# A change to a kernel

A Trainium2 kernel in raw Bass. Each change is traced through the code before it is run; then its result is given, and at the end why.

## The inputs

From the reference program:

~~~python
D_MODEL = 1024
BATCH = 1
SEQ = 1024
DEPTH = 1
CHUNK = 64
N_MIXERS = 2
N_FOX = (DEPTH + N_MIXERS - 1) // N_MIXERS
N_S5 = DEPTH // N_MIXERS
FOX_HEADS = 16
FOX_HEAD_DIM = 64
FOX_WIDTH = FOX_HEADS * FOX_HEAD_DIM
Q_BLOCK = 128
FORGET_BIAS_INIT = 2.0
S5_WIDTH = D_MODEL
S5_GROUP = 16
S5_GROUPS = S5_WIDTH // S5_GROUP
S5_STATE = 64
DT_MIN = 1e-3
DT_MAX = 1e-1
PLE_DIM = 256
RMS_EPS = 1e-6
NEG_INF = -1e30
kernel_name = "fox_s5_interleaved_sandwich_ple"
~~~

The reference program's inputs, by name, type and shape:

~~~text
x: float32 [1, 1024, 1024]
p: float32 [1, 1, 1024, 256]
ln_pre: float32 [1, 1024]
ln_post: float32 [1, 1024]
fox_w_in: float32 [1, 1024, 4112]
fox_b_f: float32 [1, 16]
fox_w_out: float32 [1, 1024, 1024]
s5_w_in: float32 [0, 1024, 2048]
s5_lambda_re: float32 [0, 64, 64]
s5_lambda_im: float32 [0, 64, 64]
s5_log_dt: float32 [0, 64]
s5_b_re: float32 [0, 64, 64, 16]
s5_b_im: float32 [0, 64, 64, 16]
s5_c_re: float32 [0, 64, 16, 64]
s5_c_im: float32 [0, 64, 16, 64]
s5_d: float32 [0, 1024]
s5_w_glu: float32 [0, 1024, 1024]
s5_b_glu: float32 [0, 1024]
s5_w_out: float32 [0, 1024, 1024]
ple_w_proj: float32 [1, 256, 1024]
ple_w_gate: float32 [1, 1024, 1024]
ple_b_gate: float32 [1, 1024]
~~~

## The kernel

This version passes the check below. Parts that the changes do not touch are left out, as marked.

~~~python
from contextlib import ExitStack
import numpy as np
import concourse.bass as bass
from concourse import mybir
from concourse.alu_op_type import AluOpType as ALU
F32 = mybir.dt.float32
F32R = mybir.dt.float32r
BF16 = mybir.dt.bfloat16
ACT = mybir.ActivationFunctionType
P = 128
D = 1024
T = 1024
KT = D // P
TT = T // P
HEADS = 16
HD = 64
# ... lines 17 to 22 stand in the diff
NEG = -1e30
BIG = 3e38
HALF = 512
GW = 256
GROUPS = T // GW
UNITS = 2 * GROUPS
SCALE = HD ** -0.5
MMS = 3
W_HALF = (0, 1, 0)
M_HALF = (0, 0, 1)
BLOCK = KT * MMS
HT = TT // 2
QK_BLOCKS = 4
AHEAD = 2
# ... lines 37 to 42 stand in the diff
CHUNKS = [(g, r, c) for g in range(GROUPS) for r in range(2) for c in range(g + 1)]
NCH = len(CHUNKS)
LAG = CHUNKS.index((GROUPS - 1, 0, 0))
def chunks_until(g, r):
    return CHUNKS.index((g, r, g)) + 1
FILL = (6, 8, 10, 12, 12, 12, 12, 24)
FILL_TO = [sum(FILL[:j + 1]) for j in range(TT)]
FIRST_TO = BLOCK
def step_order(first=False):
# ... lines 52 to 56 left out
    def fill(until):
        nonlocal filled
        while filled < until:
            m1 = min(until, (filled // BLOCK + 1) * BLOCK)
            order.append(("fill", filled, m1))
            filled = m1
            if filled % BLOCK == 0:
                order.append(("block", filled // BLOCK - 1))
    if first:
        fill(BLOCK // 2)
    for j in range(TT):
# ... lines 68 to 74 left out
        if j % 2 == 0 and mine:
            fill(share(1))
            order.append(("turn", *mine[0]))
        order += [("take", j, 1), ("exp", j, 0)]
        if j % 2:
            order.append(("scale", j - 1))
        for q, chunk in enumerate(mine):
# ... lines 82 to 85 left out
            fill(share(q + 2))
# ... lines 87 to 89 left out
        fill(until)
        if j % 2:
            order.append(("scale", j))
    return order
TAIL = [("turn", 0, LAG)] + [x for n in range(LAG, NCH) for x in
        ([("turn", 0, n + 1)] if n + 1 < NCH else []) +
        [("fill", (n - LAG) * 2 * BLOCK // (NCH - LAG), (n + 1 - LAG) * 2 * BLOCK // (NCH - LAG)), ("weigh", 0, n)]]
# ... lines 97 to 103 left out
def build(nc, x_t, wv, w_all, w_ple, p_t, f_bias, vectors, scratch, out_t):
    with ExitStack() as ctx:
        def sb(name, shape, dt):
            return ctx.enter_context(nc.sbuf_tensor(name, shape, dt))
        def sem(name):
            return ctx.enter_context(nc.semaphore(name))
# ... lines 110 to 116 left out
        vo = sb("vo", [P, PAIRS, T], F32)
# ... lines 118 to 124 left out
        fl = sb("fl", [P, TT, HEADS], F32)
        vecs = sb("vecs", [P, 3, KT], F32)
        bf = sb("bf", [HEADS, 1], F32)
        col = sb("col", [P, 4, TT], F32)
# ... lines 129 to 132 left out
        ps = ctx.enter_context(nc.psum_tensor("ps", [P, 8, HALF], F32))
        SB, TB, OB, PB = 0, 4, 6, 7
        BLOCK_BANK, FB = (0, 1, 4, 5), 2
        g_pre_sb, g_post_sb, b_gate_sb = (vecs[:, i, :] for i in range(3))
        wv_raw = [lp[:, i * KT * VC:(i + 1) * KT * VC].rearrange("p (k n) -> p k n", k=KT) for i in range(2)]
        x_sum = [cb[:, 0, :], cb[:, 1, :], lp[:, 2 * KT * VC:2 * KT * VC + T]]
        square = [cb[:, 1, :], wraw[:, 1, :]]
        wv_sp = qk[:].rearrange("p a b t -> p (a b t)")[:, 0:KT * 2 * VC].rearrange("p (k h n) -> p k h n", k=KT, h=2)
# ... lines 141 to 143 left out
        work = [lp[:, i * HALF:(i + 1) * HALF] for i in range(2)]
        x_res = [lp[:, (2 + i) * HALF:(3 + i) * HALF] for i in range(4)]
# ... lines 146 to 152 left out
        def o_tile(c, n):
            return vo[:, bass.ds(c, 1), half(n)].rearrange("p o n -> p (o n)")
        def f32(ap):
            return ap.bitcast(F32)
        def banks(bank, n=2):
            return ps[:, bank:bank + n, :].rearrange("p b n -> p (b n)")
# ... lines 159 to 161 left out
        x_in = [sem(f"x_in{k}") for k in range(KT)]
        wv0_in = [sem(f"wv0_in{i}") for i in range(KT // 2)]
        w_in = [sem(f"w_in{i}") for i in range(2)]
        wv_in = [sem(f"wv_in{i}") for i in range(2)]
        x_res_in = [sem(f"x_res_in{i}") for i in range(4)]
        ple_in = [sem(f"ple_in{i}") for i in range(2)]
        out_done = [sem(f"out_done{i}") for i in range(2)]
        p_in = [sem(f"p_in{i}") for i in range(PK)]
# ... lines 170 to 177 stand in the diff
            "logits_ready", "logits_set", "probs_set", "sums_inverted", "probs_scaled"))
        (turned, pt_hi, pt_lo, pv_done, o_copied, o_added, vs_hi, vs_lo) = map(sem, (
            "turned", "pt_hi", "pt_lo", "pv_done", "o_copied", "o_added", "vs_hi", "vs_lo"))
        (unit_ready, z_joined, z_sig, z_mul, oz_set, oz_hi, oz_lo, p_hi, p_lo) = map(sem, (
            "unit_ready", "z_joined", "z_sig", "z_mul", "oz_set", "oz_hi", "oz_lo", "p_hi", "p_lo"))
        (y_set, sq_set, sq_added, sum_ready, x1_scaled, x1_set, x1_hi, x1_lo) = map(sem, (
            "y_set", "sq_set", "sq_added", "sum_ready", "x1_scaled", "x1_set", "x1_hi", "x1_lo"))
        (ple_hi, ple_lo, ple_ready, g_sig, g_mul, g_add) = map(sem, (
            "ple_hi", "ple_lo", "ple_ready", "g_sig", "g_mul", "g_add"))
        act_passed, dve_passed, pool_passed = map(sem, ("act_passed", "dve_passed", "pool_passed"))
        block = ctx.enter_context(nc.Block())
        def later(c, n=0):
            return n > 0 or not (isinstance(c, int) and c < 2)
        def units(eng, unit, c0=0, c1=KT):
            with eng.Fori(c0 // 2, c1 // 2) as i:
                for par in range(2):
                    unit(i * 2 + par, par)
# ... lines 195 to 197 left out
        def _(sp):
            def load_w(u, par, back=0):
                if not isinstance(u, int) or u >= 2:
                    sp.wait_ge(w_lo, u - 1)
                sp.dma_start(wraw[:, par, :], w_all[bass.ds(u - back, 1), :, :].rearrange("o p n -> p (o n)")).then_inc(w_in[par], 16)
            def load_gates(pr):
                for r in range(2):
                    sp.dma_start(cb[:, r, :], scratch[bass.ds(pr * 2 + r, 1), :].to_broadcast([P, T])).then_inc(cb_in, 16)
            def load_wv0(kk):
                k = slice(2 * kk, 2 * kk + 2)
                sp.dma_start(wv_raw[0][:, k, :], wv[0, :, k, :]).then_inc(wv0_in[kk], 16)
            sp.dma_start(vecs[:], vectors).then_inc(vecs_in, 16)
            for k in range(KT):
                sp.dma_start(vo[:, k, :], x_t[k, :, :]).then_inc(x_in[k], 16)
                if k % 2 == 0:
                    load_wv0(k // 2)
            sp.dma_start(bf[:], f_bias).then_inc(bf_in, 16)
            sp.dma_start(wv_raw[1], wv[1, :, :, :]).then_inc(wv_in[1], 16)
            load_w(0, 0)
            for c in range(2, QUADS):
                sp.wait_ge(wv_lo, (c - 1) * KT // 2)
                sp.dma_start(wv_raw[c % 2], wv[c, :, :, :]).then_inc(wv_in[c % 2], 16)
            sp.wait_ge(squares_added, KT - 1)
            load_w(1, 1)
            load_w(2, 0)
            sp.wait_ge(gate_dve, 6)
            sp.dma_start(scratch, gate_work[0]).then_inc(gates_out, 16)
            sp.wait_ge(gates_out, 16)
            sp.wait_ge(x_lo, 2 * KT)
            load_gates(0)
            load_w(3, 1)
            with sp.Fori(0, PAIRS - 1) as pr:
                load_w(pr * 2 + 4, 0)
                load_w(pr * 2 + 5, 1)
                sp.wait_ge(logits_set, (pr + 1) * 2 * TT)
                load_gates(pr + 1)
            load_w(U0, 0)
            load_w(U0 + 1, 1)
            sp.wait_ge(logits_set, PAIRS * 2 * TT)
            for k in range(PK):
                sp.dma_start(cb[:, k, :], p_t[k, :, :]).then_inc(p_in[k], 16)
            def load_units(v0, v1, back):
                units(sp, lambda v, par: load_w(v + U0, par, back), v0, v1)
            def load_ple(c, n, par):
                if later(c, n):
                    sp.wait_ge(ple_lo, n * KT + c - 1)
                sp.dma_start(ple_raw[par], w_ple[bass.ds(c, 1), :, :].rearrange("o p n -> p (o n)")).then_inc(ple_in[par], 16)
            def load_x(e):
                if e >= 4:
                    sp.wait_ge(x1_set, e - 3)
# ... lines 248 to 254 stand in the diff
            load_ple(1, 0, 1)
            load_units(V_Y + KT, V_G, ZU + KT)
            for i in range(4):
                load_w(U0 + V_G + i, i % 2, ZU + KT)
                for e in (2 * i + 4, 2 * i + 5):
                    load_x(e)
                if i < 2:
                    load_ple(i + 2, 0, i)
            def store(c, n, par):
                sp.wait_ge(g_add, n * KT + c + 1)
                sp.dma_start(out_t[bass.ds(c, 1), :, half(n)].rearrange("o p n -> p (o n)"), work[par]).then_inc(out_done[par], 16)
            def g_unit(c, n, par):
                load_w(c + (U0 + V_G + n * KT + 4), par, ZU + (n + 1) * KT)
                load_ple(c + 4, n, par)
                store(c, n, par)
            units(sp, lambda c, par: g_unit(c, 0, par), 0, KT - 4)
            for c in range(KT - 4, KT):
                load_w(c + U0 + V_G + 4, c % 2, ZU + 2 * KT)
# ... lines 273 to 277 left out
            units(sp, lambda c, par: g_unit(c, 1, par), 0, KT - 4)
            units(sp, lambda c, par: store(c, 1, par), KT - 4)
            for par in range(2):
                sp.wait_ge(out_done[par], KT * 16)
        @block.gpsimd
        def _(pool):
# ... lines 284 to 286 left out
            nc.gpsimd.affine_select(out=ident[:], in_=zeros[:], compare_op=ALU.not_equal, fill=1.0, base=0,
                                    pattern=[[-1, P]], channel_multiplier=1).then_inc(const_set, 1)
            nc.gpsimd.affine_select(out=mask16[:], in_=zeros[:], compare_op=ALU.is_ge, fill=NEG, base=0,
# ... lines 290 to 292 left out
            for k in range(1, KT):
                pool.wait_ge(squares, k + 1)
                if k >= 2:
                    pool.wait_ge(squares_added, k - 1)
                nc.gpsimd.tensor_tensor(sq_sum, sq_sum, square[k % 2], ALU.add).then_inc(squares_added, 1)
            def w_split(u, par):
                pool.wait_ge(w_hi, u + 1)
                nc.gpsimd.tensor_tensor(wsp[:, par, 1, :], wraw[:, par, :], f32(wsp[:, par, 0, :]), ALU.subtract).then_inc(w_lo, 1)
            w_split(0, 0)
            pool.wait_ge(sum_ready, 1)
            for k in range(KT):
                if k < KT - 1:
                    pool.wait_ge(tiles_used, (QUADS - 1) * (KT - 1) + k + 1)
                else:
                    pool.wait_ge(v_ready, QUADS * TT)
# ... lines 308 to 310 left out
            for u in range(1, 3):
                w_split(u, u % 2)
            def v_split(pr, first):
                if not first:
                    pool.wait_ge(o_added, pr * UNITS)
                for i, (t0, t1) in enumerate(((0, 2), (2, TT))):
                    pool.wait_ge(vs_hi, pr * 2 + i + 1)
                    src = vo[:, bass.ds(pr, 1), t0 * P:t1 * P].rearrange("p o (s d) -> p (o s) d", d=HD)
                    v = vs[:, t0:t1, :, :].rearrange("p t r d -> p (t r) d")
                    wait_apart(pool, pool_passed)
                    nc.gpsimd.tensor_tensor(v[:, :, HD:P], src, f32(v[:, :, 0:HD]), ALU.subtract).then_inc(vs_lo, 1)
            def o_add(pr, n, split):
# ... lines 323 to 328 left out
                dst = vo[head, bass.ds(pr, 1), g * GW:(g + 1) * GW].rearrange("p o n -> p (o n)")
                wait_apart(pool, pool_passed)
                nc.gpsimd.tensor_tensor(dst, oc[head, 0, :], oc[head, 1, :], ALU.add).then_inc(o_added, 1)
            def step(pr, first=False):
                for what, *a in step_order(first):
                    if what == "logits":
                        if a[0] == 0:
                            if not first:
                                pool.wait_ge(o_added, pr * UNITS - 2)
                            w_split(pr * 2 + 3, 1)
# ... lines 339 to 342 left out
                        if a[0] == 5:
                            pool.wait_ge(o_added, pr * UNITS + 3)
                            w_split(pr * 2 + 4, 0)
                            split = w_lo, pr * 2 + 5
                    elif what == "weigh":
                        o_add(pr - a[0], a[1], split)
            step(0, first=True)
            with pool.Fori(1, PAIRS) as pr:
                step(pr)
            pool.wait_ge(o_added, PAIRS * UNITS - 2)
            w_split(U0 + 1, 1)
            split = w_lo, U0 + 2
            for what, *a in TAIL:
                if what == "weigh":
                    o_add(PAIRS - 1, a[1], split)
                elif what == "fill" and a[1] == BLOCK:
                    w_split(U0 + 2, 0)
                    split = w_lo, U0 + 3
            pool.wait_ge(o_added, PAIRS * UNITS)
            w_split(U0 + 3, 1)
            def gate_o(c, n, par, item):
# ... lines 364 to 377 stand in the diff
                for h in range(2):
                    pool.wait_ge(x_res_in[(2 * i + h) % 4], (n * KT + 2 * i + h) // 4 * 16 + 16)
                    pool.wait_ge(x1_scaled, n * KT + 2 * i + h + 1)
                    y = vo[:, 2 * i + h, half(n)]
                    nc.gpsimd.tensor_tensor(y, y, x_res[(2 * i + h) % 4], ALU.add).then_inc(x1_set, 1)
            def plain(first):
                return lambda c, par: w_split(c + (U0 + first + 2), par)
            units(pool, plain(V_Y))
            for n in range(2):
                first = V_Y + KT + n * KT
                units(pool, plain(first), 0, KT // 2)
                for i in range(KT // 2):
                    add_x(n, i)
                    w_split(U0 + first + KT // 2 + i + 2, i % 2)
            units(pool, plain(V_G + KT), 0, KT - 2)
        @block.tensor
        def _(pe):
            mm = nc.tensor.matmul
            pe.wait_ge(const_set, 4)
            def v_chunk(c, after=False):
                for k in range(KT):
                    pe.wait_ge(x_lo, k + 1)
                    if k % 2 == 0:
                        pe.wait_ge(wv_lo, c * (KT // 2) + k // 2 + 1)
                    for t in range(TT):
                        if k == 0 and after:
                            pe.wait_ge((v_used_act, v_used_dve)[t % 2], (c - 1) * (TT // 2) + t // 2 + 1)
                        for n in range(MMS):
                            m = mm(ps[:, t, 0:VC], (xh, xl)[M_HALF[n]][:, k, t * P:(t + 1) * P], wv_sp[:, k, W_HALF[n], :],
                                   start=(k == 0 and n == 0), stop=(k == KT - 1 and n == MMS - 1))
                        if k == KT - 1:
                            m.then_inc(v_ready, 1)
                    if k < KT - 1:
                        m.then_inc(tiles_used, 1)
            def spread_rstd(bank, halves):
                for n in range(halves):
                    m = mm(ps[:, bank + n, :], ones[:], diag[:, 4 * n:4 * n + 4, :].rearrange("p t n -> p (t n)"),
                           start=True, stop=True)
                m.then_inc(rstd_spread, 1)
            def sum_squares(bank, at, t0, t1):
                for t in range(t0, t1):
                    m = mm(ps[:, bank, at + t - t0:at + t - t0 + 1], sq_sum[:, t * P:(t + 1) * P], ones[:, 0:1],
# ... lines 420 to 435 stand in the diff
                    last = mm(ps[:, bank, :], wsp[:, par, W_HALF[e], k * P:(k + 1) * P],
                              (xh, xl)[M_HALF[e]][:, k, n * HALF:(n + 1) * HALF], start=(m == 0), stop=(m == BLOCK - 1))
                return last
            def qk_part(pr, f0, f1):
                b, m0 = divmod(f0, BLOCK)
                if m0 == 0:
# ... lines 442 to 445 left out
                if m0 + f1 - f0 == BLOCK:
                    last.then_inc(block_ready, 1)
            for b in range(QK_BLOCKS):
                if b % 2 == 0:
                    pe.wait_ge(w_lo, b // 2 + 1)
                pe.wait_ge((v_used_act, v_used_dve)[b % 2], QUADS * TT // 2 - TT // 2 + BLOCK_BANK[b] // 2 + 1)
                for k in range(KT):
                    if b == 0:
                        pe.wait_ge(x_lo, KT + k + 1)
                    last = project(b // 2, b % 2, k * MMS, (k + 1) * MMS, BLOCK_BANK[b])
                last.then_inc(block_ready, 1)
# ... lines 457 to 462 stand in the diff
            def logits(pr, par, j, first):
                w, nb = key_width(j)
                part = w // nb
                cols = max(part, 2 * P)
                if j == 0:
                    pe.wait_ge(block_lo, (pr + 1) * QK_BLOCKS - 1)
# ... lines 469 to 472 left out
                for e in range(MMS):
                    for b in range(nb):
                        for r in range(2):
                            head = slice(HD * r, HD * r + HD)
                            mm(ps[:, SB + 2 * r + b, 0:cols], qk[head, par, W_HALF[e], j * P:(j + 1) * P],
                               qk[head, par, 2 + M_HALF[e], b * part:b * part + cols],
                               start=(e == 0), stop=(e == MMS - 1 and b < nb - 1), skip_group_check=True)
                for r in range(2):
                    mm(ps[:, SB + 2 * r + nb - 1, part - P:part], ident16[:], mask16[:], start=False, stop=True,
                       skip_group_check=True).then_inc(logits_ready, 1)
            def turn(pr, n):
# ... lines 484 to 486 left out
                if not isinstance(pr, int) or pr * NCH + n >= 2:
                    pe.wait_ge(pt_lo, pr * NCH + n - 1)
                for i in range(2):
                    for q in range(2):
                        key, query = 2 * c + i, 2 * g + q
                        src = zeros[:] if key > query else lp_at(r, query)[:, key * P:(key + 1) * P]
                        m = nc.tensor.transpose(ps[:, TB + n % 2, i * GW + q * P:i * GW + (q + 1) * P], src, ident[:])
                m.then_inc(turned, 1)
            def weigh(pr, n):
                g, r, c = CHUNKS[n]
                if c == 0:
                    if g == 0 and r == 0:
                        pe.wait_ge(vs_lo, pr * 2 + 1)
                    if not (isinstance(pr, int) and pr == 0 and g == 0 and r == 0):
# ... lines 501 to 504 left out
                for i in range(2):
                    for h in range(2):
                        m = mm(ps[:, OB, 0:GW], vs[:, 2 * c + i, r, :], pt[:, n % 2, h, i, :],
                               start=(c == 0 and i == 0 and h == 0), stop=(c == g and i == 1 and h == 1))
                m.then_inc(pv_done, 1)
            def step(pr, par, first=False):
                for what, *a in step_order(first):
                    if what == "logits":
                        logits(pr, par, a[0], first and a[0] == 0)
                    elif what == "turn":
                        turn(pr - a[0], a[1])
                    elif what == "fill":
                        qk_part(pr + 1, a[0], a[1])
                    elif what == "weigh":
                        weigh(pr - a[0], a[1])
            step(0, 0, first=True)
            with pe.Fori(0, (PAIRS - 2) // 2) as i:
# ... lines 522 to 524 left out
            for what, *a in TAIL:
                if what == "turn":
                    turn(PAIRS - 1, a[1])
                elif what == "weigh":
                    weigh(PAIRS - 1, a[1])
                else:
                    if a[0] == 0:
                        pe.wait_ge(logits_set, PAIRS * 2 * TT)
                    v, m0 = divmod(a[0], BLOCK)
                    if m0 == 0:
                        pe.wait_ge(w_lo, U0 + v + 1)
                    m = project(v, 0, m0, m0 + a[1] - a[0], v)
                    if m0 + a[1] - a[0] == BLOCK:
                        m.then_inc(unit_ready, 1)
            def unit(v, par, n, split=None):
                pe.wait_ge(w_lo, v + U0 + 1)
                for k in range(KT):
                    if split is not None:
# ... lines 543 to 554 stand in the diff
                else:
                    pe.wait_ge(z_mul, len(JOINED) + 2 * ZU - 1 + c)
                first = isinstance(c, int) and c == 0
                unit(c + (V_Y + n * KT), par, n, split=oz_lo if first else None)
            def embed(c, par, n):
                pe.wait_ge(ple_lo, c + (n * KT + 1))
                if later(c, n):
                    pe.wait_ge(g_mul, c + (n * KT - 1))
                for m in range(PK * MMS):
                    k, e = divmod(m, MMS)
                    last = mm(ps[:, 2 + par, :], ple_sp[:, par, W_HALF[e], k * P:(k + 1) * P],
                              p_sp[:, M_HALF[e], k, half(n)], start=(m == 0), stop=(m == PK * MMS - 1))
                last.then_inc(ple_ready, 1)
            def g_unit(c, par, n):
# ... lines 569 to 571 left out
                first = isinstance(c, int) and c == 0
                unit(c + (V_G + n * KT), par, n, split=x1_lo if first else None)
            def half_units(unit_, n, norm=None):
                peeled = 2 if norm is None else 4
                for c in range(peeled):
                    unit_(c, c % 2, n)
                    if norm is not None and c == 0:
                        pe.wait_ge(sq_added, (norm + 1) * KT)
                        sum_squares(6, norm * HT, norm * HT, (norm + 1) * HT)
                    if norm is not None and c == 2:
                        pe.wait_ge(diag_set, norm + 2)
                        spread_rstd(7, 1)
                units(pe, lambda c, par: unit_(c, par, n), peeled)
# ... lines 585 to 590 left out
        def _(act):
            A = nc.scalar.activation
            act.wait_ge(vecs_in, 16)
            def wv_split(c, par, kk, c_int):
                if c_int == 0:
                    act.wait_ge(wv0_in[kk], 16)
                elif kk == 0:
# ... lines 598 to 603 left out
                A(wv_sp[:, 2 * kk:2 * kk + 2, 0, :], wv_raw[par][:, 2 * kk:2 * kk + 2, :], ACT.Copy).then_inc(wv_hi, 1)
            for k in range(KT):
                act.wait_ge(x_in[k], 16)
                A(xh[:, k, :], vo[:, k, :], ACT.Copy, scale=g_pre_sb[:, k:k + 1]).then_inc(x_hi, 1)
                if k % 2 == 0:
                    wv_split(0, 0, k // 2, 0)
                if k >= 3:
                    act.wait_ge(squares_added, k - 2)
                A(square[k % 2] if k else sq_sum, vo[:, k, :], ACT.Square).then_inc(squares, 1)
            def root(which, tiles):
                act.wait_ge(col_dve, which * 5 + 1)
                A(col[:, 3, 0:tiles], col[:, 1, 0:tiles], ACT.Ln).then_inc(col_act, 1)
                act.wait_ge(col_act, which * 2 + 1)
                A(col[:, 2, 0:tiles], col[:, 3, 0:tiles], ACT.Exp, scale=-0.5).then_inc(col_act, 1)
            def x_split(k):
                act.wait_ge(x_scaled, k + 1)
                A(xh[:, k, :], x_sum[k % 3], ACT.Copy).then_inc(x_hi, 1)
            def w_split(u, par, before, count):
                act.wait_ge(w_in[par], (u - par + 2) * 8)
# ... lines 623 to 630 stand in the diff
                else:
# ... lines 632 to 646 stand in the diff
            w_split(1, 1, None, 0)
            act.wait_ge(gate_dve, 2)
            A(gate_work[2], gate_work[2], ACT.Exp).then_inc(gate_act, 1)
            act.wait_ge(gate_act, 1)
            A(gate_work[3], gate_work[2], ACT.Ln, bias=1.0).then_inc(gate_act, 1)
            def block_split(pr, par, b, bank):
                act.wait_ge(block_ready, pr * QK_BLOCKS + b + 1)
                A(qk[:, par, 2 * (b // 2), (b % 2) * HALF:(b % 2 + 1) * HALF], ps[:, bank, :], ACT.Copy).then_inc(block_hi, 1)
            for b in range(QK_BLOCKS):
                block_split(0, 0, b, BLOCK_BANK[b])
                if b == 1:
                    w_split(2, 0, block_ready, 2)
            def exp(pr, j, r):
                act.wait_ge(logits_set, pr * 2 * TT + 2 * j + r + 1)
                A(lp_at(r, j), lp_at(r, j), ACT.Exp, scale=-1.0, bias=nmax[:, 2 * j + r:2 * j + r + 1],
                  accum_out=rsum[:, 2 * j + r:2 * j + r + 1]).then_inc(probs_set, 1)
            def turned_hi(pr, n):
                act.wait_ge(turned, pr * NCH + n + 1)
                if not isinstance(pr, int) or pr * NCH + n >= 2:
                    act.wait_ge(pv_done, pr * NCH + n - 1)
                A(pt[:, n % 2, 0, :, :], ps[:, TB + n % 2, :].rearrange("p (i n) -> p i n", i=2), ACT.Copy).then_inc(pt_hi, 1)
            def o_copy(pr, n):
# ... lines 669 to 671 left out
                unit = pr * UNITS + 2 * g + r
                act.wait_ge(pv_done, pr * NCH + n + 1)
                if not isinstance(pr, int) or unit >= 2:
                    act.wait_ge(o_added, unit - 1)
                head = slice(HD * r, HD * r + HD)
                A(oc[head, 0, :], ps[0:HD, OB, 0:GW], ACT.Copy)
                A(oc[head, 1, :], ps[HD:P, OB, 0:GW], ACT.Copy).then_inc(o_copied, 1)
            def v_split(pr, first):
                if not first:
                    act.wait_ge(pv_done, pr * NCH)
                for t0, t1 in ((0, 2), (2, TT)):
                    src = vo[:, bass.ds(pr, 1), t0 * P:t1 * P].rearrange("p o (s d) -> p (o s) d", d=HD)
                    wait_apart(act, act_passed)
                    A(vs[:, t0:t1, :, 0:HD].rearrange("p t r d -> p (t r) d"), src, ACT.Copy).then_inc(vs_hi, 1)
            def step(pr, par, first=False):
                for what, *a in step_order(first):
                    if what == "logits":
                        if a[0] == 0:
                            w_split(pr * 2 + 3, 1, block_ready, (pr + 1) * QK_BLOCKS)
                        if a[0] == 2:
                            v_split(pr, first)
                        if a[0] == 5:
                            w_split(pr * 2 + 4, 0, block_ready, (pr + 1) * QK_BLOCKS + 2)
                    elif what == "exp":
                        exp(pr, *a)
                    elif what == "turn":
                        turned_hi(pr - a[0], a[1])
                    elif what == "block":
                        block_split(pr + 1, 1 - par, a[0], PB)
                    elif what == "weigh":
# ... lines 702 to 707 stand in the diff
                step(i * 2 + 2, 0)
            step(PAIRS - 1, (PAIRS - 1) % 2)
            w_split(U0 + 1, 1, block_ready, (PAIRS + 1) * QK_BLOCKS)
# ... lines 711 to 746 stand in the diff
            for i in range(KT // 2):
                split_pair(0, i, oz_hi)
                z_unit(KT // 2 + i, i % 2, 1)
            act.wait_ge(oz_set, len(JOINED) + 2 * ZU)
            def y_unit(c, par, n):
                unit_weights(c + (V_Y + n * KT), par)
                if later(c, n):
                    act.wait_ge(sq_added, c + (n * KT - 1))
                A(work[par], ps[:, par, :], ACT.Square).then_inc(sq_set, 1)
                wait_apart(act, act_passed)
                A(o_tile(c, n), ps[:, par, :], ACT.Copy, scale=g_post_sb[:, bass.ds(c, 1)]).then_inc(y_set, 1)
            for c in range(2):
                y_unit(c, c, 0)
            units(act, lambda c, par: y_unit(c, par, 0), 2, KT // 2)
# ... lines 761 to 764 left out
            root(1, HT)
            y_unit(1, 1, 1)
            units(act, lambda c, par: y_unit(c, par, 1), 2, KT // 2)
            def ple_split(c, par, n):
# ... lines 769 to 771 left out
                A(ple_sp[:, par, 0, :], ple_raw[par], ACT.Copy).then_inc(ple_hi, 1)
# ... lines 773 to 777 left out
            def g_weights(c, par, n):
                unit_weights(c + (V_G + n * KT), par)
                if isinstance(c, int) and c >= KT - 2:
# ... lines 781 to 783 left out
            def g_unit(c, par, n):
# ... lines 785 to 789 left out
                A(work[par], ps[:, par, :], ACT.Sigmoid,
# ... lines 791 to 795 left out
            root(2, HT)
            g_unit(0, 0, 0)
            g_both(1, 1, 0)
            units(act, lambda c, par: g_both(c, par, 0), 2, KT // 2)
# ... lines 800 to 802 left out
            units(act, lambda c, par: g_both(c, par, 1), 0, KT - 2)
# ... lines 804 to 807 left out
        def _(dve):
            tt, ts, stt = nc.vector.tensor_tensor, nc.vector.tensor_scalar, nc.vector.scalar_tensor_tensor
            def lo(out, whole, hi, done):
                tt(out, whole, f32(hi), ALU.subtract).then_inc(done, 1)
            def factors(which, sums, count):
                n, tiles = which * 5, TT if which == 0 else HT
                mean, factor, work_ = (col[:, i, 0:tiles] for i in (1, 2, 3))
                dve.wait_ge(sum_ready, count)
                ts(mean, sums, 1.0 / D, EPS, ALU.mult, ALU.add).then_inc(col_dve, 1)
                dve.wait_ge(col_act, which * 2 + 2)
                tt(work_, factor, factor, ALU.mult).then_inc(col_dve, 1)
                dve.wait_ge(col_dve, n + 2)
                tt(work_, work_, mean, ALU.mult).then_inc(col_dve, 1)
                dve.wait_ge(col_dve, n + 3)
                ts(work_, work_, -0.5, 1.5, ALU.mult, ALU.add).then_inc(col_dve, 1)
                dve.wait_ge(col_dve, n + 4)
                tt(factor, factor, work_, ALU.mult).then_inc(col_dve, 1)
                dve.wait_ge(col_dve, n + 5)
                dve.wait_ge(const_set, 4)
                tt(diag[:, 0:tiles, :], ident[:, None, :].to_broadcast([P, tiles, P]),
                   factor[:, :, None].to_broadcast([P, tiles, P]), ALU.mult).then_inc(diag_set, 1)
            dve.wait_ge(vecs_in, 16)
            def wv_lo_part(c, kk):
                dve.wait_ge(wv_hi, c * (KT // 2) + kk + 1)
                k = slice(2 * kk, 2 * kk + 2)
                lo(wv_sp[:, k, 1, :], wv_raw[c % 2][:, k, :], wv_sp[:, k, 0, :], wv_lo)
            for k in range(KT):
                dve.wait_ge(x_hi, k + 1)
                stt(out=xl[:, k, :], in0=vo[:, k, :], scalar=g_pre_sb[:, k:k + 1], in1=f32(xh[:, k, :]),
# ... lines 837 to 843 stand in the diff
            def x_rest(k):
# ... lines 845 to 850 stand in the diff
                            x_scale(k)
                        if k:
                            x_rest(k - 1)
                if c + 1 < QUADS:
                    for kk in range(KT // 2 - 1):
                        wv_lo_part(c + 1, kk)
                for t in range(1, TT, 2):
# ... lines 858 to 867 stand in the diff
                if c + 1 < QUADS:
                    wv_lo_part(c + 1, KT // 2 - 1)
            x_rest(KT - 1)
            w0, w1, w2, w3 = gate_work
            dve.wait_ge(bf_in, 16)
            dve.wait_ge(fl_turned, 1)
            ts(w1, ps[0:HEADS, FB:FB + 2, :].rearrange("p b n -> p (b n)"), bf[:], None, ALU.add).then_inc(gate_dve, 1)
            dve.wait_ge(gate_dve, 1)
            stt(out=w2, in0=w1, scalar=-1.0, in1=w1, op0=ALU.mult, op1=ALU.min).then_inc(gate_dve, 1)
            dve.wait_ge(gate_act, 2)
            stt(out=w2, in0=w1, scalar=0.0, in1=w3, op0=ALU.min, op1=ALU.subtract).then_inc(gate_dve, 1)
            nc.vector.memset(w0, 1.0).then_inc(gate_dve, 1)
            dve.wait_ge(gate_dve, 4)
            nc.vector.tensor_tensor_scan(w1, w0, w2, 0.0, ALU.mult, ALU.add).then_inc(gate_dve, 1)
            dve.wait_ge(gate_dve, 5)
            ts(w0, w1, -1.0 / SCALE, None, ALU.mult).then_inc(gate_dve, 1)
            def block_rest(pr, par, b, bank):
                dve.wait_ge(block_hi, pr * QK_BLOCKS + b + 1)
                lo(qk[:, par, 2 * (b // 2) + 1, half(b % 2)], ps[:, bank, :], qk[:, par, 2 * (b // 2), half(b % 2)], block_lo)
            for b in range(QK_BLOCKS):
                block_rest(0, 0, b, BLOCK_BANK[b])
            def take(pr, j, r, first):
# ... lines 890 to 894 left out
                elif not first:
# ... lines 896 to 898 left out
                src = ps[:, SB + 2 * r:SB + 2 * r + nb, 0:w // nb]
                nc.vector.tensor_tensor_reduce(
                    out=lp_at(r, j).rearrange("p (b n) -> p b n", b=nb), in0=src,
                    in1=cb[:, r, 0:w].rearrange("p (b n) -> p b n", b=nb), scale=-SCALE, scalar=BIG,
                    op0=ALU.add, op1=ALU.min, accum_out=nmax[:, 2 * j + r:2 * j + r + 1]).then_inc(logits_set, 1)
            def scale(pr, j):
# ... lines 905 to 908 left out
                for r in range(2):
                    n = 2 * j + r
                    dve.wait_ge(sums_inverted, pr * 2 * TT + n + 1)
                    ts(lp_at(r, j), lp_at(r, j), rinv[:, n:n + 1], None, ALU.mult).then_inc(probs_scaled, 1)
            def turned_lo(pr, n):
                dve.wait_ge(pt_hi, pr * NCH + n + 1)
                lo(pt[:, n % 2, 1, :, :], ps[:, TB + n % 2, :].rearrange("p (i n) -> p i n", i=2), pt[:, n % 2, 0, :, :], pt_lo)
            def step(pr, par, first=False):
                for what, *a in step_order(first):
                    if what == "take":
                        take(pr, *a, first)
                    elif what == "scale":
                        scale(pr, a[0])
                    elif what == "turn":
                        turned_lo(pr - a[0], a[1])
                    elif what == "block":
                        block_rest(pr + 1, 1 - par, a[0], PB)
            step(0, 0, first=True)
            with dve.Fori(0, (PAIRS - 2) // 2) as i:
# ... lines 928 to 945 stand in the diff
            def split_pair(n, i, hi_done, done):
                for k in (2 * i, 2 * i + 1):
# ... lines 948 to 956 stand in the diff
                z_unit(KT // 2 + i, i % 2, 1)
            dve.wait_ge(p_lo, PK)
            def y_unit(c, par, n):
                dve.wait_ge(sq_set, c + (n * KT + 1))
                sums = sq_sum[:, half(n)]
                if isinstance(c, int) and c == 0:
                    nc.vector.tensor_copy(sums, work[par]).then_inc(sq_added, 1)
                else:
                    dve.wait_ge(sq_added, c + n * KT)
                    tt(sums, sums, work[par], ALU.add).then_inc(sq_added, 1)
            def spread_norm(n):
                dve.wait_ge(rstd_spread, n + 2)
                nc.vector.tensor_copy(rstd_y[:, half(n)], ps[:, 7, :]).then_inc(rstd_set, 1)
                dve.wait_ge(rstd_set, n + 2)
            def x1_pair(n, i):
                for k in (2 * i, 2 * i + 1):
                    y = vo[:, k, half(n)]
                    dve.wait_ge(y_set, n * KT + k + 1)
                    tt(y, y, rstd_y[:, half(n)], ALU.mult).then_inc(x1_scaled, 1)
# ... lines 976 to 978 left out
            units(dve, lambda c, par: y_unit(c, par, 0), 2, KT // 2)
# ... lines 980 to 983 left out
            factors(1, ps[:, 6, 0:HT], 2)
# ... lines 985 to 996 left out
            def g_unit(c, par, n, more=True):
                if not more:
                    pass
                elif isinstance(c, int) and c >= KT - 2:
# ... lines 1001 to 1005 left out
                tt(work[par], ps[:, 2 + par, :], work[par], ALU.mult).then_inc(g_mul, 1)
                dve.wait_ge(g_mul, c + (n * KT + 1))
                tt(work[par], work[par], o_tile(c, n), ALU.add).then_inc(g_add, 1)
            factors(2, ps[:, 6, HT:TT], 3)
# ... lines 1010 to 1052 left out
~~~

## The check

Each version is built for the chip and then run in the instruction-level simulator with its race detector on. The run must end, and the outputs must be finite and agree with the reference within bounds. A version can fail by a data race, a semaphore race, a deadlock, NaN or inf, wrong values, a read of memory that it has not written, or a refusal by the build. The simulator fills memory that was never written with NaN and refuses most reads of bytes that still belong to an earlier tile. The race detector takes semaphore waits and drains, with what follows from them, as order. Queue order serves between TensorE's matmuls and transposes, except in the row-tile case below; on another engine it does not order a compute instruction's write after an earlier compute instruction's read, whatever the distance. It also counts as data races, when nothing orders them, two engines on one PSUM bank and 32-partition quadrant, reads included; two matmuls from different row tiles of one tiling mode into one bank and quadrant; and two Pool instructions in which different Q7 cores both read or both write the same 16 partitions, the cores being counted from each operand's start partition. A wait on an engine's compute instruction covers its earlier compute instructions. Most reads of SBUF or PSUM bytes last written under another tensor's name are refused, padding included.

## Change 1, to the kernel above

~~~diff
--- before.py
+++ after.py
@@ -17,6 +17,7 @@
 PAIRS = HEADS // 2
 QUADS = HEADS // 4
 VC = 4 * HD + 4
+RAW = 2
 PLE = 256
 PK = PLE // P
 EPS = 1e-6
@@ -37,6 +38,9 @@
 U0 = 2 * PAIRS + AHEAD
 ZU = KT - AHEAD
 JOINED = [(n, c) for n in range(2) for c in range(AHEAD)]
+JOIN_AT = 2
+def z_item(v):
+    return v if isinstance(v, int) and v < JOIN_AT else v + len(JOINED)
 V_Y = 2 * ZU
 V_G = V_Y + 2 * KT
 V_END = V_G + 2 * KT
@@ -170,8 +174,8 @@
         (vecs_in, bf_in, cb_in, gates_out) = map(sem, ("vecs_in", "bf_in", "cb_in", "gates_out"))
         (zeros_set, const_set, x_hi, x_lo, wv_hi, wv_lo, tiles_used, v_ready, v_used_act, v_used_dve) = map(sem, (
             "zeros_set", "const_set", "x_hi", "x_lo", "wv_hi", "wv_lo", "tiles_used", "v_ready", "v_used_act", "v_used_dve"))
-        (squares, squares_added, col_act, col_dve, diag_set, rstd_spread, rstd_set, fl_turned, gate_act, gate_dve) = map(sem, (
-            "squares", "squares_added", "col_act", "col_dve", "diag_set", "rstd_spread", "rstd_set", "fl_turned", "gate_act", "gate_dve"))
+        (squares, squares_added, raw_scaled, col_act, col_dve, diag_set, rstd_spread, rstd_set, fl_turned, gate_act, gate_dve) = map(sem, (
+            "squares", "squares_added", "raw_scaled", "col_act", "col_dve", "diag_set", "rstd_spread", "rstd_set", "fl_turned", "gate_act", "gate_dve"))
         (w_hi, w_lo, block_ready, block_hi, block_lo, x_summed, x_scaled) = map(sem, (
             "w_hi", "w_lo", "block_ready", "block_hi", "block_lo", "x_summed", "x_scaled"))
         (logits_ready, logits_set, probs_set, sums_inverted, probs_scaled) = map(sem, (
@@ -248,7 +252,7 @@
                 sp.dma_start(x_res[e % 4], x_t[e % KT, :, half(e // KT)]).then_inc(x_res_in[e % 4], 16)
             load_units(2, ZU, 0)
             load_units(ZU, V_Y + KT, ZU)
-            sp.wait_ge(z_mul, len(JOINED))
+            sp.wait_ge(z_mul, JOIN_AT + len(JOINED))
             for e in range(4):
                 load_x(e)
             load_ple(0, 0, 0)
@@ -364,14 +368,14 @@
                 pool.wait_ge(z_mul, item + 1)
                 wait_apart(pool, pool_passed)
                 nc.gpsimd.tensor_tensor(o_tile(c, n), o_tile(c, n), work[par], ALU.mult).then_inc(oz_set, 1)
+            for v in range(JOIN_AT):
+                gate_o(v + AHEAD, 0, v % 2, v)
             for i, (n, c) in enumerate(JOINED):
-                gate_o(c, n, i % 2, i)
-            def z_unit(c, par, n, weights=True):
-                if weights:
-                    w_split(c + (U0 + n * ZU - AHEAD + 2), par)
-                gate_o(c, n, par, c + (len(JOINED) + n * ZU - AHEAD))
-            for c in range(AHEAD, AHEAD + 2):
-                z_unit(c, c % 2, 0, weights=False)
+                gate_o(c, n, i % 2, JOIN_AT + i)
+            def z_unit(c, par, n):
+                v = c + (n * ZU - AHEAD)
+                w_split(v + (U0 + 2), par)
+                gate_o(c, n, par, z_item(v))
             units(pool, lambda c, par: z_unit(c, par, 0), AHEAD + 2)
             units(pool, lambda c, par: z_unit(c, par, 1), AHEAD)
             def add_x(n, i):
@@ -420,16 +424,18 @@
                            start=True, stop=True)
                 m.then_inc(sum_ready, 1)
             v_chunk(0)
+            v_chunk(1, after=True)
             pe.wait_ge(squares_added, KT - 1)
-            sum_squares(0, VC, 0, TT)
-            v_chunk(1, after=True)
+            pe.wait_ge(v_used_act, 2 * TT // 2 - TT // 2 + 1)
+            sum_squares(0, 0, 0, TT)
+            pe.wait_ge(col_dve, 1)
+            v_chunk(2, after=True)
             pe.wait_ge(diag_set, 1)
             for used in (v_used_act, v_used_dve):
-                pe.wait_ge(used, TT // 2 + 2)
+                pe.wait_ge(used, 2 * TT // 2 + 2)
             spread_rstd(2, 2)
             pe.wait_ge(rstd_set, 1)
-            with pe.Fori(2, QUADS) as c:
-                v_chunk(c, after=True)
+            v_chunk(3, after=True)
             def project(par, n, m0, m1, bank):
                 for m in range(m0, m1):
                     k, e = divmod(m, MMS)
@@ -457,6 +463,7 @@
                 if b == 0:
                     for used in (v_used_act, v_used_dve):
                         pe.wait_ge(used, QUADS * TT // 2)
+                    pe.wait_ge(raw_scaled, 3)
                     for t in range(TT):
                         m = nc.tensor.transpose(ps[0:HEADS, FB + t // 4, (t % 4) * P:(t % 4 + 1) * P], fl[:, t, :], ident[:])
                     m.then_inc(fl_turned, 1)
@@ -543,12 +550,13 @@
                         pe.wait_ge(split, n * KT + k + 1)
                     last = project(par, n, k * MMS, (k + 1) * MMS, par)
                 last.then_inc(unit_ready, 1)
-            for n in range(2):
-                def z_unit(c, par):
-                    v = c + (n * ZU - AHEAD)
-                    pe.wait_ge(z_mul, v + (len(JOINED) - 1))
-                    unit(v, par, n)
-                units(pe, z_unit, AHEAD if n else AHEAD + 2)
+            def z_unit(v, par, n):
+                pe.wait_ge(z_mul, z_item(v - 2) + 1)
+                unit(v, par, n)
+            for v in (2, 3):
+                z_unit(v, v % 2, 0)
+            units(pe, lambda v, par: z_unit(v, par, 0), 4, ZU)
+            units(pe, lambda v, par: z_unit(v, par, 1), ZU, V_Y)
             def y_unit(c, par, n):
                 if later(c, n):
                     pe.wait_ge(y_set, c + (n * KT - 1))
@@ -623,8 +631,9 @@
                 if before is not None:
                     act.wait_ge(before, count)
                 A(wsp[:, par, 0, :], wraw[:, par, :], ACT.Copy).then_inc(w_hi, 1)
-            root(0, TT)
             for c in range(QUADS):
+                if c == RAW:
+                    root(0, TT)
                 if c + 1 < QUADS:
                     for kk in range(KT // 2 - 1):
                         wv_split(c + 1, (c + 1) % 2, kk, c + 1)
@@ -632,15 +641,16 @@
                     w_split(0, 0, None, 0)
                     for k in range(KT - 2):
                         x_split(k)
-                if c == 0:
+                if c == RAW:
                     act.wait_ge(col_dve, 5)
                 for t in range(0, TT, 2):
                     if c == QUADS - 1 and t == 4:
                         x_split(KT - 2)
                     act.wait_ge(v_ready, c * TT + t + 1)
                     A(vo[:, 2 * c:2 * c + 2, t * P:(t + 1) * P], ps[:, t, 0:2 * P].rearrange("p (a n) -> p a n", a=2),
-                      ACT.Copy, scale=col[:, 2, t:t + 1])
-                    A(fl[:, t, 4 * c:4 * c + 4], ps[:, t, 2 * P:VC], ACT.Copy, scale=col[:, 2, t:t + 1]).then_inc(v_used_act, 1)
+                      ACT.Copy, scale=col[:, 2, t:t + 1] if c >= RAW else 1.0)
+                    A(fl[:, t, 4 * c:4 * c + 4], ps[:, t, 2 * P:VC], ACT.Copy,
+                      scale=col[:, 2, t:t + 1] if c >= RAW else 1.0).then_inc(v_used_act, 1)
                 if c + 1 < QUADS:
                     wv_split(c + 1, (c + 1) % 2, KT // 2 - 1, c + 1)
             x_split(KT - 1)
@@ -702,6 +712,7 @@
                         o_copy(pr - a[0], a[1])
             act.wait_ge(v_used_dve, QUADS * TT // 2)
             act.wait_ge(v_used_act, QUADS * TT // 2)
+            act.wait_ge(raw_scaled, 3)
             step(0, 0, first=True)
             with act.Fori(0, (PAIRS - 2) // 2) as i:
                 step(i * 2 + 1, 1)
@@ -711,36 +722,33 @@
             def unit_weights(v, par):
                 act.wait_ge(unit_ready, v + 1)
                 w_split(v + (U0 + 2), par, None, 0)
+            def sigmoid_z(src, par, item):
+                if not (isinstance(item, int) and item < 2):
+                    act.wait_ge(oz_set, item - 1)
+                A(work[par], src, ACT.Sigmoid).then_inc(z_sig, 1)
+            def z_unit(c, par, n):
+                v = c + (n * ZU - AHEAD)
+                unit_weights(v, par)
+                sigmoid_z(ps[:, par, :], par, z_item(v))
             for what, *a in TAIL:
                 if what == "turn":
                     turned_hi(PAIRS - 1, a[1])
                 elif what == "weigh":
                     o_copy(PAIRS - 1, a[1])
                 elif a[1] == BLOCK:
-                    unit_weights(0, 0)
-            def sigmoid_z(src, par, item):
-                if not (isinstance(item, int) and item < 2):
-                    act.wait_ge(oz_set, item - 1)
-                A(work[par], src, ACT.Sigmoid).then_inc(z_sig, 1)
+                    z_unit(AHEAD, 0, 0)
             def split_pair(n, i, done):
                 for k in (2 * i, 2 * i + 1):
                     if done is x1_hi:
                         act.wait_ge(x1_set, n * KT + k + 1)
                     A(xh[:, k, half(n)], vo[:, k, half(n)], ACT.Copy).then_inc(done, 1)
-            unit_weights(1, 1)
+            z_unit(AHEAD + 1, 1, 0)
             for i in range(len(JOINED)):
                 act.wait_ge(z_joined, i + 1)
-                sigmoid_z(x_res[i % 2], i % 2, i)
+                sigmoid_z(x_res[i % 2], i % 2, JOIN_AT + i)
             for k in range(PK):
                 act.wait_ge(p_in[k], 16)
                 A(p_sp[:, 0, k, :], cb[:, k, :], ACT.Copy).then_inc(p_hi, 1)
-            def z_unit(c, par, n, weights=True):
-                v = c + (n * ZU - AHEAD)
-                if weights:
-                    unit_weights(v, par)
-                sigmoid_z(ps[:, par, :], par, v + len(JOINED))
-            for c in range(AHEAD, AHEAD + 2):
-                z_unit(c, c % 2, 0, weights=False)
             units(act, lambda c, par: z_unit(c, par, 0), AHEAD + 2)
             units(act, lambda c, par: z_unit(c, par, 1), AHEAD, KT // 2)
             act.wait_ge(oz_set, len(JOINED) + ZU)
@@ -837,7 +845,6 @@
                     op0=ALU.mult, op1=ALU.subtract).then_inc(x_lo, 1)
                 if k % 2 == 0:
                     wv_lo_part(0, k // 2)
-            factors(0, ps[:, 0, VC:VC + TT], 1)
             def x_scale(k):
                 dve.wait_ge(x_summed, k + 1)
                 tt(x_sum[k % 3], x_sum[k % 3], rstd_x, ALU.mult).then_inc(x_scaled, 1)
@@ -845,6 +852,16 @@
                 dve.wait_ge(x_hi, KT + k + 1)
                 lo(xl[:, k, :], x_sum[k % 3], xh[:, k, :], x_lo)
             for c in range(QUADS):
+                if c == RAW:
+                    factors(0, ps[:, 0, 0:TT], 1)
+                    dve.wait_ge(v_used_act, RAW * TT // 2)
+                    dve.wait_ge(v_used_dve, RAW * TT // 2)
+                    scales = col[:, 2, :][:, None, :, None]
+                    for part in range(RAW):
+                        v = vo[:, 2 * part:2 * part + 2, :].rearrange("p a (t n) -> p a t n", t=TT)
+                        tt(v, v, scales.to_broadcast([P, 2, TT, P]), ALU.mult).then_inc(raw_scaled, 1)
+                    gates = fl[:, :, 0:4 * RAW]
+                    tt(gates, gates, col[:, 2, :][:, :, None].to_broadcast([P, TT, 4 * RAW]), ALU.mult).then_inc(raw_scaled, 1)
                 if c == QUADS - 1:
                     for k in range(KT - 1):
                         if k < KT - 2:
@@ -858,10 +875,11 @@
                     if c == QUADS - 1 and t > 1:
                         (x_rest if t == 5 else x_scale)((KT - 2, KT - 2, KT - 1)[t // 2 - 1])
                     dve.wait_ge(v_ready, c * TT + t + 1)
+                    scale_v = col[:, 2, t:t + 1] if c >= RAW else 1.0
                     ts(vo[:, 2 * c:2 * c + 2, t * P:(t + 1) * P], ps[:, t, 0:2 * P].rearrange("p (a n) -> p a n", a=2),
-                       col[:, 2, t:t + 1], None, ALU.mult)
-                    ts(fl[:, t, 4 * c:4 * c + 4], ps[:, t, 2 * P:VC], col[:, 2, t:t + 1], None, ALU.mult).then_inc(v_used_dve, 1)
-                if c == 1:
+                       scale_v, None, ALU.mult)
+                    ts(fl[:, t, 4 * c:4 * c + 4], ps[:, t, 2 * P:VC], scale_v, None, ALU.mult).then_inc(v_used_dve, 1)
+                if c == QUADS - 2:
                     dve.wait_ge(rstd_spread, 1)
                     nc.vector.tensor_copy(rstd_x, banks(2)).then_inc(rstd_set, 1)
                     dve.wait_ge(rstd_set, 1)
@@ -928,18 +946,23 @@
                 step(i * 2 + 1, 1)
                 step(i * 2 + 2, 0)
             step(PAIRS - 1, (PAIRS - 1) % 2)
+            def gate_z(z, par, item):
+                dve.wait_ge(z_sig, item + 1)
+                tt(work[par], z, work[par], ALU.mult).then_inc(z_mul, 1)
             for what, *a in TAIL:
                 if what == "turn":
                     turned_lo(PAIRS - 1, a[1])
+                elif what == "fill" and a[1] == BLOCK:
+                    gate_z(ps[:, 0, :], 0, 0)
+            gate_z(ps[:, 1, :], 1, 1)
             dve.wait_ge(turned, PAIRS * NCH)
             dve.wait_ge(block_lo, (PAIRS + 1) * QK_BLOCKS)
             for i, (n, c) in enumerate(JOINED):
                 if i >= 2:
-                    dve.wait_ge(z_mul, i - 1)
+                    dve.wait_ge(z_mul, JOIN_AT + i - 1)
                 tt(x_res[i % 2], f32(qk[:, 0, 2 * c, half(n)]), f32(qk[:, 0, 2 * c + 1, half(n)]), ALU.add).then_inc(z_joined, 1)
                 dve.wait_ge(z_joined, i + 1)
-                dve.wait_ge(z_sig, i + 1)
-                tt(work[i % 2], x_res[i % 2], work[i % 2], ALU.mult).then_inc(z_mul, 1)
+                gate_z(x_res[i % 2], i % 2, JOIN_AT + i)
             for k in range(PK):
                 dve.wait_ge(p_hi, k + 1)
                 lo(p_sp[:, 1, k, :], cb[:, k, :], p_sp[:, 0, k, :], p_lo)
@@ -948,9 +971,8 @@
                     dve.wait_ge(hi_done, n * KT + k + 1)
                     lo(xl[:, k, half(n)], vo[:, k, half(n)], xh[:, k, half(n)], done)
             def z_unit(c, par, n):
-                dve.wait_ge(z_sig, c + (len(JOINED) + n * ZU - AHEAD + 1))
-                tt(work[par], ps[:, par, :], work[par], ALU.mult).then_inc(z_mul, 1)
-            units(dve, lambda c, par: z_unit(c, par, 0), AHEAD)
+                gate_z(ps[:, par, :], par, z_item(c + (n * ZU - AHEAD)))
+            units(dve, lambda c, par: z_unit(c, par, 0), AHEAD + 2)
             units(dve, lambda c, par: z_unit(c, par, 1), AHEAD, KT // 2)
             for i in range(KT // 2):
                 split_pair(0, i, oz_hi, oz_lo)
~~~

### Trace

1. Hunks in order.
 - `RAW = 2`, `JOIN_AT = 2`, `z_item(v)`: two V chunks kept unscaled; renumbering of the z gating items.
 - Semaphore `raw_scaled` added.
 - SP: the wait before `load_x` rises from 4 to 6 on `z_mul`.
 - Pool: `gate_o` for units 0, 1 now precedes the four JOINED items; w_split index rewritten through v.
 - PE: `sum_squares` moves after `v_chunk(1)`, to bank 0 columns 0..7; `Fori(2, QUADS)` unrolled; wait on `raw_scaled` before the `fl` transposes; z units wait through `z_item`.
 - ACT: `root(0, TT)` moves to c == 2; scale 1.0 for chunks 0, 1; sigmoid of unit 0 inside TAIL, of unit 1 after it; wait on `raw_scaled`.
 - DVE: `factors(0)` at c == 2, three in-place multiplies on `vo` and `fl`, `rstd_x` copy at c == 2, `gate_z` inside TAIL.

2. Bank 0 around the sums. Can `sum_squares(0, 0, 0, TT)` overwrite chunk 1, tile 0 before it is read? ACT reads even tiles and raises `v_used_act` on its second activation, so c=1, t=0 gives 4+1 = 5. PE waits `2 * TT // 2 - TT // 2 + 1` = 8-4+1 = 5. DVE reads only odd banks. Next, DVE's `ts(mean, sums, ...)` reads ps[:,0,0:8] after `sum_ready` 1 and raises `col_dve` to 1; PE's `pe.wait_ge(col_dve, 1)` stands before `v_chunk(2)`. Bank 0 is clean both ways. Each sum matmul has its own column and is a start-and-stop group, so the bank-wide bit clear of `first_mm` described by the Trainium skill's PSUM page loses nothing.

3. Cycle between PE, ACT and DVE at c = 2? DVE has finished c=1, including `wv_lo_part(2, ...)`, so `wv_lo` reaches 12. DVE waits `sum_ready`, whose inputs are `squares_added` 7 and `v_used_act` 5; both precede ACT's `root`. ACT does Ln and Exp (`col_act` 2), DVE reaches `col_dve` 5, writes `diag`, scales. ACT meanwhile runs wv splits of chunk 3, which depend at most on chunk 2's matmuls, and those need, beside the `x_lo` and `wv_lo` counts that DVE has already reached, `col_dve` 1 and `v_used` 5..8. The chain has no loop.

4. `spread_rstd(2, 2)` writes banks 2 and 3. PE waits both counters for 8+2 = 10: ACT tiles 0, 2 and DVE tiles 1, 3 of chunk 2, exactly those banks. DVE copies at `c == QUADS - 2` = 2 after its tiles 5, 7, then does `wv_lo_part(3, 3)`. PE waits `rstd_set` 1 before `v_chunk(3)`. `x_scale` first reads `rstd_x` at c=3. Order holds.

5. With `root` moved, what orders chunk 0's writes into `vo[:, 0:2]` after the reads of x there? Reads: ACT xh and Square, DVE `stt`. On ACT and DVE, same-engine queue order does not serve for a compute instruction's write after an earlier compute instruction's read. The write waits `v_ready` 1; PE reached that after `x_lo` 8; DVE's eighth `stt` waited `x_hi` 8; that ACT instruction is xh of k=7 and covers Square of k=0..6. Chunks 0 and 1 touch rows 0..3, so they are covered. Square of k=7 concerns row 7 (chunk 3), and PE by then has waited `squares_added` 7, which descends from `squares` 8. No race for ACT or DVE.

6. The raw multiplies. DVE waits `v_used_act` 8 and `v_used_dve` 8: every tile of chunks 0, 1 written, fl included since the inc sits on the fl instruction. `factors` ended with a wait on `col_dve` 5, so col[:,2] is settled. `vo[:, 2*part:2*part+2, :]` viewed [P,2,8,128] times col[p,2,t]: element (a, t, n) gets token tile t's factor, the same as the old per-tile scale. `gates` is fl[:,:,0:8], heads of chunks 0 and 1 only. Operand legality: in1 has steps 0, 1, 0 over three free dims; the skill's scalar-operand page gives this layout three 3-D patterns, and partitions come from dim 0. Both SBUF inputs start at partition 0.

7. Concurrent neighbours: ACT may write fl[:, t, 8:12] and vo[:, 4:6] of chunk 2 while DVE scales fl[:,:,0:8] and vo[:, 0:4]. Bytes are disjoint, although interleaved for fl. ACT and DVE already write interleaved tiles of vo in each chunk.

8. Readers of scaled data. PE's `fl` transposes: `pe.wait_ge(raw_scaled, 3)`. ACT's `v_split` in step 0: `act.wait_ge(raw_scaled, 3)` before it. Pool's `v_split` reads after `vs_hi`, so behind ACT. No other printed reader of raw rows exists. The immediate 1.0 is legal for both `activation` and `tensor_scalar`.

9. TAIL. CHUNKS has 2+4+6+8 = 20 entries, LAG = 12, so fills are 6 wide: 0-6, ..., 18-24 at n=15, ..., 42-48 at n=19. `a[1] == BLOCK` fires once. ACT: `z_unit(2, 0, 0)` has v=0, waits `unit_ready` 1, splits weight 20, then writes work[0] = lp[:, 0:512].

10. Does lp[:, 0:512] still hold probabilities? PE has issued turns up to 16 before `unit_ready` 1; turns 17..19 are (3,1,c), reading `lp_at(1, 6)` and `lp_at(1, 7)` only. The body of `lp_at` is left out. Its buffer starts at column 0, and rows for r=0 or low j placed first would put these far above column 512; no printed line places query 6 or 7 of r=1 at the base. All earlier reads are covered by `unit_ready`. work[1] is written after `unit_ready` 2, which follows the last turn. x_res still waits `turned` 160 on DVE.

11. Could DVE's `gate_z` in TAIL close a cycle? It follows turned_lo(16) and waits `z_sig` 1. ACT reaches that after turned_hi(16), needing weigh 14, needing turned_lo(14), already issued. PE's fill at n=15 needs `w_lo` 19 and no later DVE work. Pool's o_add needs no gate. After the loop ACT does unit 1, DVE gates item 1. No cycle.

12. Banks 0 and 1: ACT reads, `z_sig` orders DVE, `z_mul` orders PE. PE v=2 waits z_item(0)+1 = 1, v=3 waits 2, v=4 waits 2+4+1 = 7, which is item 6 = v2. v=6: z_item(4)+1 = 9, item 8 = v4. v=11: item 13 = v9, same bank. y c=0 waits 15: item 14 = v10, bank 0. Inside `Fori`, v is at least 4, so v-2 is at least 2 and the +4 is right.

13. Work buffers: items alternate parity (0,1 | 0,1,0,1 | 0,1...). `sigmoid_z` item i waits `oz_set` i-1, that is, item i-2 gated. Pool's order 0, 1, JOINED 2..5, then 6.. matches DVE's `z_mul` order: two gates, four JOINED, then c=4.. . JOINED i=2 waits `z_mul` 3, item 2, the former user of x_res[0]. SP's 6 covers all JOINED. `oz_set` 10 still means six n=0 units plus four joined.

14. Pool weights: v=c-2 gives w_split(c+18), the old index; n=1 gives v=c+4 and item c+8, as before. Pool's first gate follows w_split(21), supplied by ACT's unit 1. It closes.

15. Weighing: no fault found. The riskiest new access is the early sigmoid write into lp[:, 0:512], closed by `unit_ready` 1 apart from the unseen layout; next is the write of vo chunk 0 without `root` before it, closed by `x_hi` 8 through `x_lo` and `v_ready`. The forecast is a pass, with a small remainder on the three-dim broadcast operand and on `lp_at`.

Verdict before the run: it passes the check (chance of passing: 85 in 100).

### Result

The version passed the check.

## Why change 1 passed

A near version failed with a data race:

~~~text
PsumBankConflict: PSUM bank conflict (core 0): PE WRITE(ps) and the earlier Activation READ(ps) both use PSUM bank 0, partitions 0-31, and nothing orders them: the earlier instruction is Activation instruction #37 and engine PE is only synchronized with Activation instructions through #32.
Prior Instruction I-4834 : ACT Activation out=[dt.float32@fl_set+4:[[128, 128], [1, 4]]] in=[dt.float32@ps_set+256:[[4096, 128], [1, 4]], 0, 1, 0] func=ActivationFunctionType.Copy  update:S[v_used_act]++1
[cut]
~~~

From that version to this one:

~~~diff
--- before.py
+++ after.py
@@ -427,5 +427,7 @@
             v_chunk(1, after=True)
             pe.wait_ge(squares_added, KT - 1)
-            sum_squares(0, VC, 0, TT)
+            pe.wait_ge(v_used_act, 2 * TT // 2 - TT // 2 + 1)
+            sum_squares(0, 0, 0, TT)
+            pe.wait_ge(col_dve, 1)
             v_chunk(2, after=True)
             pe.wait_ge(diag_set, 1)
@@ -852,5 +854,5 @@
             for c in range(QUADS):
                 if c == RAW:
-                    factors(0, ps[:, 0, VC:VC + TT], 1)
+                    factors(0, ps[:, 0, 0:TT], 1)
                     dve.wait_ge(v_used_act, RAW * TT // 2)
                     dve.wait_ge(v_used_dve, RAW * TT // 2)
~~~

The weak point is PSUM bank 0 when the sums of squares move behind `v_chunk(1, after=True)`. ACT empties tile 0 of chunk 1 from that bank, and the sums matmuls write it. The line `pe.wait_ge(v_used_act, 2 * TT // 2 - TT // 2 + 1)` waits for 8-4+1 = 5. Chunk 0 gives 4 increments, so the fifth comes from the last ACT read of that tile.

The near version lacks this wait. Its message names `ps_set+256` read into `fl_set+4`: t = 0, c = 1, exactly that read. The PE write has no id; by the code it is the sums, since `v_chunk(2, after=True)` waits for `v_used_act` 5 before its own bank 0 write. Different columns do not help: by the check's rule and the Trainium skill's PSUM page, two engines conflict per bank and 32-partition quadrant.

The second added wait, `pe.wait_ge(col_dve, 1)`, keeps chunk 2's matmuls behind DVE's `ts(mean, sums, ...)`. Whether its absence alone fails is not run.

Before the change, ACT's chunk 0 reads stood behind `root(0, TT)`, which needed the sums, and `v_chunk(1)` waited for `v_used_act`.

The later places, `raw_scaled` and the `z_item` counts, also close. A run on the chip: not run.

The trace in hindsight. The forecast was right. Step 2 decided it: it found the same read the near version's message names, recounted the wait as 5, and saw the return order through `col_dve` 1. The recounts agree: 20 chunks with LAG 12, `z_mul` waits of 1, 2 and 7 for units 2, 3 and 4, 15 for the first y unit, and weight 21 before Pool's first gate.

Step 10 rested on the left-out body of `lp_at`, and step 3 on left-out waits in `wv_split`. The pass settles, for the build and the simulator, the layout doubt and the broadcast operand with steps 0, 1, 0.

To carry over. When a matmul into a PSUM bank is moved past a point where another engine begins reading that bank, check for a wait covering that engine's last read and one covering the result's reader before the next matmul there; separate columns give no protection.
